# End-of-program handling of the prefetched per-layer small-weights load on the Activation queue of a two-layer hybrid attention trunk

A Trainium2 kernel in raw Bass, reviewed for correctness before it was run.

## The reference

~~~python
import math
import jax, jax.numpy as jnp
from jax import lax
import numpy as np
D_MODEL = 1024
BATCH = 1
SEQ = 256
DEPTH = 2
HEAD_DIM = 64
ROT_DIM = HEAD_DIM // 4
ROPE_THETA = 500000.0
EPS = 1e-6
NEG = -1e30
FORCE_SCORE = 1e9
Q_BLOCK = 128
DSA_HEADS = 8
DSA_WIDTH = DSA_HEADS * HEAD_DIM
DSA_KV_RANK = 128
IDX_HEADS = 4
IDX_DIM = 64
DSA_TOPK_MAX = 256
POOL_GROUPS = 4
POOL_WINDOWS = (2, 4, 8, 16)
POOL_WIDTH = 512
POOL_GDIM = POOL_WIDTH // POOL_GROUPS
NSA_HEADS = 8
NSA_KV_HEADS = 2
NSA_REP = NSA_HEADS // NSA_KV_HEADS
NSA_WIDTH = NSA_HEADS * HEAD_DIM
NSA_KV_COLS = 2 * NSA_KV_HEADS * HEAD_DIM
CMP_LEN = 32
CMP_STRIDE = 16
CMP_HIDDEN = 128
SEL_BLOCK = 64
SEL_N = 8
WINDOW = 256
D_FF = 2816
IN_SPLITS = (
    DSA_WIDTH,
    DSA_KV_RANK,
    IDX_HEADS * IDX_DIM,
    IDX_DIM,
    IDX_HEADS,
    POOL_WIDTH,
    NSA_WIDTH,
    NSA_KV_COLS,
    NSA_KV_COLS,
    NSA_KV_COLS,
    NSA_HEADS * 3,
    3 * D_MODEL,
)
N_IN = sum(IN_SPLITS)
kernel_name = "hybrid_dsa_pool_nsa_macaron"
def rms_norm(x, g):
    x32 = x.astype(jnp.float32)
    y = x32 * lax.rsqrt(jnp.mean(x32 * x32, axis=-1, keepdims=True) + EPS)
    return (y * g.astype(jnp.float32)).astype(x.dtype)
def swiglu(x, w_gate, w_up, w_down):
    return (jax.nn.silu(x @ w_gate) * (x @ w_up)) @ w_down
def rope_tables(positions):
    inv_freq = ROPE_THETA ** (-jnp.arange(0, ROT_DIM, 2, dtype=jnp.float32) / ROT_DIM)
    ang = positions.astype(jnp.float32)[..., None] * inv_freq
    return jnp.cos(ang), jnp.sin(ang)
def partial_rope(x, cos, sin):
    half = ROT_DIM // 2
    shape = cos.shape[:2] + (1,) * (x.ndim - 3) + (half,)
    c = cos.reshape(shape)
    s = sin.reshape(shape)
    x1 = x[..., :half].astype(jnp.float32)
    x2 = x[..., half:ROT_DIM].astype(jnp.float32)
    r1 = (x1 * c - x2 * s).astype(x.dtype)
    r2 = (x2 * c + x1 * s).astype(x.dtype)
    return jnp.concatenate([r1, r2, x[..., ROT_DIM:]], axis=-1)
def masked_softmax(s, mask):
    return jax.nn.softmax(jnp.where(mask, s.astype(jnp.float32), NEG), axis=-1)
def dsa_mixer(q, c_kv, iq, ik, iw, kv_norm, w_ukv, cos, sin):
    B, S = q.shape[:2]
    q = partial_rope(q.reshape(B, S, DSA_HEADS, HEAD_DIM), cos, sin) * (HEAD_DIM ** -0.5)
    kv = rms_norm(c_kv, kv_norm) @ w_ukv
    k = partial_rope(kv[..., :HEAD_DIM], cos, sin)
    v = kv[..., HEAD_DIM:]
    iq = partial_rope(iq.reshape(B, S, IDX_HEADS, IDX_DIM), cos, sin) * (IDX_DIM ** -0.5)
    ik = partial_rope(ik, cos, sin)
    iw = (iw * (IDX_HEADS ** -0.5)).astype(jnp.float32)
    top_k = min(DSA_TOPK_MAX, S // 4)
    key_pos = jnp.arange(S)
    gather = jax.vmap(lambda table, idx: table[idx])
    def block(q0):
        t = q0 + jnp.arange(Q_BLOCK)
        qb = lax.dynamic_slice_in_dim(q, q0, Q_BLOCK, axis=1)
        iqb = lax.dynamic_slice_in_dim(iq, q0, Q_BLOCK, axis=1)
        iwb = lax.dynamic_slice_in_dim(iw, q0, Q_BLOCK, axis=1)
        logits = jnp.einsum('bqhd,bsd->bqhs', iqb, ik).astype(jnp.float32)
        score = jnp.einsum('bqhs,bqh->bqs', jax.nn.relu(logits), iwb)
        score = jnp.where(key_pos[None, None, :] <= t[None, :, None], score, NEG)
        _, sel = lax.top_k(score, top_k)
        kg = gather(k, sel)
        vg = gather(v, sel)
        s = jnp.einsum('bqhd,bqkd->bhqk', qb, kg)
        p = masked_softmax(s, (sel <= t[None, :, None])[:, None])
        return jnp.einsum('bhqk,bqkd->bqhd', p.astype(vg.dtype), vg)
    out = lax.map(block, jnp.arange(S // Q_BLOCK) * Q_BLOCK)
    return out.transpose(1, 0, 2, 3, 4).reshape(B, S, DSA_WIDTH)
def pool_mixer(u, pool_w, pool_scale):
    B, S, _ = u.shape
    u32 = u.reshape(B, S, POOL_GROUPS, POOL_GDIM).astype(jnp.float32)
    csum = jnp.pad(jnp.cumsum(u32, axis=1), ((0, 0), (1, 0), (0, 0), (0, 0)))
    t = jnp.arange(S)
    pooled = []
    for g, w in enumerate(POOL_WINDOWS):
        lo = jnp.maximum(t + 1 - w, 0)
        cnt = (t + 1 - lo).astype(jnp.float32)
        win_sum = csum[:, 1:, g] - csum[:, lo, g]
        pooled.append(win_sum / cnt[None, :, None] - u32[:, :, g])
    pooled = jnp.stack(pooled, axis=2).astype(u.dtype)
    y = jnp.einsum('bsgc,gcd->bsgd', pooled, pool_w)
    return y.reshape(B, S, POOL_WIDTH) * pool_scale
def nsa_mixer(q, kv_cmp, kv_sel, kv_win, gates, cmp_pos, cmp_w1, cmp_w2, cos, sin):
    B, S = q.shape[:2]
    G, R = NSA_KV_HEADS, NSA_REP
    q = partial_rope(q.reshape(B, S, G, R, HEAD_DIM), cos, sin) * (HEAD_DIM ** -0.5)
    def split_kv(kv):
        kv = kv.reshape(B, S, 2, G, HEAD_DIM)
        return partial_rope(kv[:, :, 0], cos, sin), kv[:, :, 1]
    kc_tok, vc_tok = split_kv(kv_cmp)
    ks, vs = split_kv(kv_sel)
    kw, vw = split_kv(kv_win)
    n_cmp = (S - CMP_LEN) // CMP_STRIDE + 1
    cmp_start = jnp.arange(n_cmp) * CMP_STRIDE
    cmp_end = cmp_start + CMP_LEN - 1
    tok_idx = cmp_start[:, None] + jnp.arange(CMP_LEN)[None, :]
    def compress(x, pos, w1, w2):
        blocks = x[:, tok_idx] + pos[None, None, :, None, :]
        flat = blocks.transpose(0, 1, 3, 2, 4).reshape(B, n_cmp, G, CMP_LEN * HEAD_DIM)
        return jax.nn.gelu(flat @ w1) @ w2
    kc = compress(kc_tok, cmp_pos[0], cmp_w1[0], cmp_w2[0])
    vc = compress(vc_tok, cmp_pos[1], cmp_w1[1], cmp_w2[1])
    n_blk = S // SEL_BLOCK
    blk = jnp.arange(n_blk)
    sel_start = blk * SEL_BLOCK
    overlap = jnp.clip(jnp.minimum(cmp_end[:, None], sel_start[None, :] + SEL_BLOCK - 1)
                       - jnp.maximum(cmp_start[:, None], sel_start[None, :]) + 1, 0)
    cmp_to_sel = overlap.astype(jnp.float32) / CMP_LEN
    n_sel = min(SEL_N, n_blk)
    ks_g = ks.transpose(0, 2, 1, 3)
    vs_g = vs.transpose(0, 2, 1, 3)
    kw_pad = jnp.pad(kw, ((0, 0), (WINDOW, 0), (0, 0), (0, 0)))
    vw_pad = jnp.pad(vw, ((0, 0), (WINDOW, 0), (0, 0), (0, 0)))
    gate = jax.nn.sigmoid(gates.reshape(B, S, G, R, 3).astype(jnp.float32)).astype(q.dtype)
    gather = jax.vmap(jax.vmap(lambda table, idx: table[idx]))
    blk_off = jnp.arange(SEL_BLOCK)
    win_off = jnp.arange(WINDOW + Q_BLOCK) - WINDOW
    def block(q0):
        t = q0 + jnp.arange(Q_BLOCK)
        qb = lax.dynamic_slice_in_dim(q, q0, Q_BLOCK, axis=1)
        gb = lax.dynamic_slice_in_dim(gate, q0, Q_BLOCK, axis=1)
        s_c = jnp.einsum('bqgrd,bngd->bgrqn', qb, kc)
        m_c = cmp_end[None, :] <= t[:, None]
        p_c = masked_softmax(s_c, m_c) * jnp.any(m_c, axis=-1)[:, None]
        o_c = jnp.einsum('bgrqn,bngd->bqgrd', p_c.astype(vc.dtype), vc)
        imp = jnp.einsum('bgrqn,nj->bgqj', p_c, cmp_to_sel)
        forced = (blk[None, :] == 0) | (blk[None, :] == (t // SEL_BLOCK)[:, None])
        admissible = sel_start[None, :] <= t[:, None]
        imp = jnp.where(forced, FORCE_SCORE, jnp.where(admissible, imp, NEG))
        _, sel = lax.top_k(imp, n_sel)
        tok = (sel[..., None] * SEL_BLOCK + blk_off).reshape(B, G, Q_BLOCK, n_sel * SEL_BLOCK)
        k_s = gather(ks_g, tok)
        v_s = gather(vs_g, tok)
        s_s = jnp.einsum('bqgrd,bgqtd->bgrqt', qb, k_s)
        p_s = masked_softmax(s_s, (tok <= t[None, None, :, None])[:, :, None])
        o_s = jnp.einsum('bgrqt,bgqtd->bqgrd', p_s.astype(v_s.dtype), v_s)
        k_w = lax.dynamic_slice_in_dim(kw_pad, q0, WINDOW + Q_BLOCK, axis=1)
        v_w = lax.dynamic_slice_in_dim(vw_pad, q0, WINDOW + Q_BLOCK, axis=1)
        kpos = q0 + win_off
        diff = t[:, None] - kpos[None, :]
        m_w = (kpos[None, :] >= 0) & (diff >= 0) & (diff < WINDOW)
        s_w = jnp.einsum('bqgrd,bkgd->bgrqk', qb, k_w)
        p_w = masked_softmax(s_w, m_w)
        o_w = jnp.einsum('bgrqk,bkgd->bqgrd', p_w.astype(v_w.dtype), v_w)
        o = gb[..., 0:1] * o_c + gb[..., 1:2] * o_s + gb[..., 2:3] * o_w
        return o.reshape(B, Q_BLOCK, NSA_WIDTH)
    out = lax.map(block, jnp.arange(S // Q_BLOCK) * Q_BLOCK)
    return out.transpose(1, 0, 2, 3).reshape(B, S, NSA_WIDTH)
def setup_inputs(seed: int = 0) -> dict:
    key = jax.random.key(seed)
    ks = jax.random.split(key, 32)
    def nrm(k, shape, scale):
        return jax.random.normal(k, shape, jnp.float32) * scale
    def gain(k, shape):
        return 1.0 + 0.05 * jax.random.normal(k, shape, jnp.float32)
    L, D, F = DEPTH, D_MODEL, D_FF
    start = jax.random.randint(ks[1], (BATCH, 1), 0, 1024)
    positions = (start + jnp.arange(SEQ, dtype=jnp.int32)[None, :]).astype(jnp.int32)
    return {
        "x": nrm(ks[0], (BATCH, SEQ, D), 1.0),
        "positions": positions,
        "ffn1_norm": gain(ks[2], (L, D)),
        "ffn1_gate": nrm(ks[3], (L, D, F), D ** -0.5),
        "ffn1_up": nrm(ks[4], (L, D, F), D ** -0.5),
        "ffn1_down": nrm(ks[5], (L, F, D), F ** -0.5),
        "mix_norm": gain(ks[6], (L, D)),
        "w_in": nrm(ks[7], (L, D, N_IN), D ** -0.5),
        "dsa_kv_norm": gain(ks[8], (L, DSA_KV_RANK)),
        "dsa_w_ukv": nrm(ks[9], (L, DSA_KV_RANK, 2 * HEAD_DIM), DSA_KV_RANK ** -0.5),
        "pool_w": nrm(ks[10], (L, POOL_GROUPS, POOL_GDIM, POOL_GDIM), POOL_GDIM ** -0.5),
        "pool_scale": gain(ks[11], (L, POOL_WIDTH)),
        "nsa_cmp_pos": nrm(ks[12], (L, 2, CMP_LEN, HEAD_DIM), 0.02),
        "nsa_cmp_w1": nrm(ks[13], (L, 2, CMP_LEN * HEAD_DIM, CMP_HIDDEN), (CMP_LEN * HEAD_DIM) ** -0.5),
        "nsa_cmp_w2": nrm(ks[14], (L, 2, CMP_HIDDEN, HEAD_DIM), CMP_HIDDEN ** -0.5),
        "proj_a": nrm(ks[15], (L, DSA_WIDTH, D), DSA_WIDTH ** -0.5),
        "proj_b": nrm(ks[16], (L, POOL_WIDTH, D), POOL_WIDTH ** -0.5),
        "proj_c": nrm(ks[17], (L, NSA_WIDTH, D), NSA_WIDTH ** -0.5),
        "w_out": nrm(ks[18], (L, D, D), D ** -0.5),
        "ffn2_norm": gain(ks[19], (L, D)),
        "ffn2_gate": nrm(ks[20], (L, D, F), D ** -0.5),
        "ffn2_up": nrm(ks[21], (L, D, F), D ** -0.5),
        "ffn2_down": nrm(ks[22], (L, F, D), F ** -0.5),
        "final_norm": gain(ks[23], (D,)),
    }
def reference(x, positions, ffn1_norm, ffn1_gate, ffn1_up, ffn1_down, mix_norm, w_in,
              dsa_kv_norm, dsa_w_ukv, pool_w, pool_scale, nsa_cmp_pos, nsa_cmp_w1, nsa_cmp_w2,
              proj_a, proj_b, proj_c, w_out, ffn2_norm, ffn2_gate, ffn2_up, ffn2_down, final_norm):
    cos, sin = rope_tables(positions)
    offsets = [int(o) for o in np.cumsum(IN_SPLITS)[:-1]]
    for l in range(DEPTH):
        x = x + 0.5 * swiglu(rms_norm(x, ffn1_norm[l]), ffn1_gate[l], ffn1_up[l], ffn1_down[l])
        h = rms_norm(x, mix_norm[l])
        (a_q, a_ckv, a_iq, a_ik, a_iw, b_u, c_q, c_kv_cmp, c_kv_sel, c_kv_win, c_gate,
         merge_gate) = jnp.split(h @ w_in[l], offsets, axis=-1)
        y_a = dsa_mixer(a_q, a_ckv, a_iq, a_ik, a_iw, dsa_kv_norm[l], dsa_w_ukv[l], cos, sin)
        y_b = pool_mixer(b_u, pool_w[l], pool_scale[l])
        y_c = nsa_mixer(c_q, c_kv_cmp, c_kv_sel, c_kv_win, c_gate,
                        nsa_cmp_pos[l], nsa_cmp_w1[l], nsa_cmp_w2[l], cos, sin)
        g_a, g_b, g_c = jnp.split(jax.nn.sigmoid(merge_gate), 3, axis=-1)
        merged = g_a * (y_a @ proj_a[l]) + g_b * (y_b @ proj_b[l]) + g_c * (y_c @ proj_c[l])
        x = x + merged @ w_out[l]
        x = x + 0.5 * swiglu(rms_norm(x, ffn2_norm[l]), ffn2_gate[l], ffn2_up[l], ffn2_down[l])
    return rms_norm(x, final_norm)
_drawn_inputs = setup_inputs
def setup_inputs(seed=0):
    import zlib
    import numpy as np
    out = dict(_drawn_inputs(seed))
    spreads = {}
    factors = {'dsa_kv_norm': 4.217, 'nsa_cmp_pos': 8.0}
    for name, (base, spread) in spreads.items():
        noise = np.random.default_rng([zlib.crc32(name.encode()), seed]).standard_normal(out[name].shape)
        drawn = base * np.exp(spread * noise) if base else spread * noise
        out[name] = __import__('jax').numpy.asarray(drawn.astype(out[name].dtype))
    for name, factor in factors.items():
        out[name] = (out[name] * factor).astype(out[name].dtype)
    return out
~~~

## The kernel before

This version failed with a semaphore race:

~~~text
SemaphoreRace: The program ends on core 0 but no engine of the core is ordered after these semaphore increments. Wait for each on core 0 before the program ends (a plain Pool drain also waits for Pool's own DMAs):
  semaphore $109 small_in_sem: Activation (I-1080) (incremented it to 48)
~~~

Parts that the change does not touch are left out, as marked.

~~~python
from contextlib import ExitStack
import numpy as np
import concourse.bass as bass
from concourse import mybir
F32 = mybir.dt.float32
F32R = mybir.dt.float32r
I32 = mybir.dt.int32
ALU = mybir.AluOpType
ACT = mybir.ActivationFunctionType
AX = mybir.AxisListType
P = 128
L, S, D, F = 2, 256, 1024, 2816
TOKS = S // P
KT = D // P
HD, HALF_ROT = 64, 8
EPS = 1e-6
NEG = -1e30
TAKEN = -3e38
THETA = 500000.0
TOPK = min(256, S // 4)
N_CMP = (S - 32) // 16 + 1
WINDOWS = (2, 4, 8, 16)
UNIT = 2048
RING = 3
CREDIT = RING - 1
FCH = 256
FI = F // FCH
FFN_UNITS = 3 * FI
MIX_UNITS = 33
LAYER_UNITS = 2 * FFN_UNITS + MIX_UNITS
assert FFN_UNITS % RING == 0 and MIX_UNITS % RING == 0
PAD_UNITS = RING
C_CKV, C_IK, C_IW, C_GATE = 0, 128, 192, 196
C_S = 220
C_IQ, C_KVC, C_KVS, C_KVW, C_QN, C_QD, C_U = 220, 476, 732, 988, 1244, 1756, 2268
ZC = 2780
Z_CHUNKS = 6
CHUNKS = 12
W_G1, W_GM, W_G2, W_KVG, W_PSC, W_POS = 0, 8, 16, 24, 25, 29
W_UKV, W_POOL, W_W2 = 61, 189, 701
W_SMALL = 829
W1C = 2 * 16 * P
K_ID, K_CB, K_CMPB, K_VALID, K_BAND, K_FREQ = 0, 128, 384, 416, 418, 418 + 4 * 384
KC = K_FREQ + HALF_ROT
BATCHES = (
# ... lines 46 to 50 left out
NB = len(BATCHES)
LEAD = 2
# ... lines 53 to 73 left out
TURNS = turn_order()
TURN_AT = {n: i for i, n in enumerate(TURNS)}
PER_BANK = [len(TURNS[0::2]), len(TURNS[1::2])]
def trunk(nc, x_in, pos_in, stream, small_in, w1_in, const_in, final_in, out):
    ctx = ExitStack()
    with ctx:
        def sb(name, shape, dt=F32):
            return ctx.enter_context(nc.sbuf_tensor(name, shape, dt))
        def sem(name):
            return ctx.enter_context(nc.semaphore(name))
# ... lines 84 to 138 left out
        def bank(name):
            return ctx.enter_context(nc.psum_tensor(name, [P, 512], F32))
        G = [bank("G0"), bank("G1")]
        T = [bank("T0"), bank("T1")]
        SC = [bank("SC0"), bank("SC1")]
        O = [bank("O0"), bank("O1")]
        ACC = [[SC[0], SC[1]], [O[0], O[1]]]
# ... lines 146 to 151 left out
        pos_in_sem = sem("pos_in_sem")
        small_in_sem = sem("small_in_sem")
        w1_in_sem = sem("w1_in_sem")
        final_in_sem = sem("final_in_sem")
# ... lines 156 to 236 left out
        BY_TOK = [(0, 0), (0, 1), (1, 0), (1, 1)]
        BY_HALF = [(0, 0), (1, 0), (0, 1), (1, 1)]
        def lift_of(l, which):
            return l * 3 + which
        LIFT_ORDER = [BY_TOK, BY_TOK, BY_HALF]
        LIFT_GAIN = [W_G1, W_GM, W_G2]
        MERGED_ORDER = BY_HALF
# ... lines 244 to 307 left out
        def _(act):
# ... lines 309 to 320 left out
            def lift(l, which):
                v = lift_of(l, which)
                if which == 0:
                    act.wait_ge(small_in_sem, (l + 1) * 16)
                for j, (tok, half) in enumerate(LIFT_ORDER[which]):
                    act.wait_ge(xt_filled, v * 4 + j + 1)
# ... lines 327 to 340 left out
            def ffn(l, occ):
# ... lines 342 to 365 left out
                else:
                    act.dma_start(
                        small[:, :], small_in[bass.ds(l + 1, 1), :, :].rearrange("l p n -> p (l n)")
                    ).then_inc(small_in_sem, 16)
                swish(o * FI, 0, None)
                split(l, at, 3)
                swish(o * FI, 1, l * LAYER_UNITS + (at + 1))
                split(l, at, 4)
                with act.Fori(1, FI) as i:
                    g = o * FI + i
                    swish(g, 0, None)
                    turn_h(g)
                    split_in_loop(l, i, at, 2)
                    swish(g, 1, l * LAYER_UNITS + i * RING + at)
                    split_in_loop(l, i, at, 3)
                    split_in_loop(l, i, at, 4)
                turn_h(o * FI + FI)
                split(l, at, 3 * FI + 2)
            def mixer(l):
                at = FFN_UNITS
                lift(l, 1)
                act.wait_ge(rstd_done, lift_of(l, 1) + 1)
                def drain_z(c, tok):
                    wait_g(act, l, 2 * c + tok)
                    lo, hi = (0, C_S) if c == 0 else (C_S + (c - 1) * 512, C_S + c * 512)
                    act.activation(
                        z[:, tok, lo:hi], G[tok][:, 0 : hi - lo], ACT.Copy, scale=rs[:, tok : tok + 1]
                    ).then_inc(gz_drained, 1)
                def drain_gate(c, tok):
                    wait_g(act, l, 2 * c + tok)
                    o = (c - Z_CHUNKS) * 512
                    act.activation(
                        gates[:, tok, o : o + 512], G[tok][:, :], ACT.Tanh, scale=rs_half[:, tok : tok + 1]
                    ).then_inc(gz_drained, 1)
                def drain(name, dst, src, **kw):
                    act.wait_ge(t_filled, filled(l, name))
                    mark_drained(act.activation(dst, src, kw.pop("func", ACT.Copy), **kw), name)
                def relu(qt):
                    n = P * (qt + 1)
                    act.wait_ge(s_filled, l * (NB + 2) + qt + 1)
                    if qt:
                        act.wait_ge(index_summed, l * 2 + 1)
                    rl = sm[:, 0 : 4 * n].rearrange("p (a b n) -> p a b n", a=2, b=2)
                    for half in range(2):
                        ins = act.activation(
                            rl[:, :, half, :], SC[half][:, 0 : 2 * n].rearrange("p (a n) -> p a n", a=2),
                            ACT.Relu, scale=1.0 / 16,
                        )
                    ins.then_inc(s_drained, 1)
                def exps(b):
                    n, nh = keys_of(b), heads_of(b)
                    w = 16 if n == N_CMP else n
                    act.wait_ge(negmax_done, l * NB + b + 1)
                    if b:
                        act.wait_ge(t_filled, filled(l, turn_names(b - 1)[-1]))
                    for hh in range(nh):
                        ins = act.activation(
                            probs[:, hh * w : hh * w + n], sm[:, hh * w : hh * w + n], ACT.Exp,
                            scale=0.125, bias=negmax[:, hh : hh + 1], accum_out=sums[b % 2][:, hh : hh + 1],
                        )
                    ins.then_inc(exp_done, 1)
                def drain_probs(b):
                    if b:
                        act.wait_ge(o_filled, l * NB + b)
                    rows = N_CMP if BATCHES[b][0] == "cmp" else P
                    for j, name in enumerate(turn_names(b)):
                        n = len(turns_of(b)[j])
                        drain(
                            name, pT[0:rows, 4 * j : 4 * j + n, :].rearrange("p b q -> p (b q)"),
                            turn_bank(name)[0:rows, 0 : n * P],
                        )
                def split_y(name, dst, ks):
                    tok = int(name[-1]) if name[:2] in ("yc", "ya") else MERGED_ORDER[int(name[-1])][0]
                    act.wait_ge(t_filled, filled(l, name))
                    act.activation(
                        dst[:, ks : ks + 4, tok * P : (tok + 1) * P],
                        turn_bank(name)[:, :].rearrange("p (k t) -> p k t", k=4), ACT.Copy,
                    ).then_inc(t_hi_done, 1)
                drain_z(0, 0)
                drain_z(0, 1)
                act.wait_ge(gz_drained, l * 24 + 2)
                for tok in range(TOKS):
                    if tok:
                        act.wait_ge(kv_squares, l * 2 + 1)
                    act.activation(
                        probs[:, 0:P], z[:, tok, C_CKV : C_CKV + P], ACT.Square, accum_out=sskv[:, tok : tok + 1]
                    ).then_inc(kv_squares, 1)
                act.activation(sig[:, :, :], z[:, :, C_GATE : C_GATE + 24], ACT.Tanh, scale=0.5).then_inc(gate_tanh, 1)
                split(l, at, 3)
                drain_z(1, 0)
                drain("ckv", ckvT[:, :], turn_bank("ckv")[:, 0:S], scale=small[:, W_KVG : W_KVG + 1])
                drain_z(1, 1)
                split(l, at, 4)
                split(l, at, 5)
                drain_z(2, 0)
                drain("ik", ikT[:, :], turn_bank("ik")[:, 0:S])
                drain("iq", iqT[:, :, :].rearrange("p a t -> p (a t)"), turn_bank("iq")[:, :])
                split(l, at, 6)
                drain_z(2, 1)
                drain("kd", kdT[:, :], turn_bank("kd")[:, 0:S])
                relu(0)
                split(l, at, 7)
                drain_z(3, 0)
                kvc = turn_bank("kvc")[:, :].rearrange("p (y t) -> p y t", y=2)
                act.wait_ge(t_filled, filled(l, "kvc"))
                act.activation(kvcT[0:HD, 0:4:2, :], kvc[0:HD], ACT.Copy)
                drain("kvc", kvcT[0:HD, 1:4:2, :], kvc[HD:P])
                wait_drained(act, l, "kvc")
                act.dma_start(kvcT[HD:P, :, 0 : S - 1], kvcT[0:HD, :, 1:S]).then_inc(shifted, 16)
                relu(1)
                split(l, at, 8)
                drain_z(3, 1)
                drain("ksw", kswT[:, :, :].rearrange("p a t -> p (a t)"), turn_bank("ksw")[:, :])
                split(l, at, 9)
                drain_z(4, 0)
                for j in range(2):
                    drain(
                        f"qn{j}", qnT[:, 2 * j : 2 * j + 2, :].rearrange("p a t -> p (a t)"),
                        turn_bank(f"qn{j}")[:, :],
                    )
                split(l, at, 10)
                drain_z(4, 1)
                act.wait_ge(gelu_inner, l + 1)
                act.activation(gel[:, 3, :, :], gel[:, 2, :, :], ACT.Tanh, scale=0.7978845608028654).then_inc(
                    gelu_tanh, 1
                )
                split(l, at, 11)
                drain_z(5, 0)
                for j in range(2):
                    drain(
                        f"qd{j}", qdT[:, 2 * j : 2 * j + 2, :].rearrange("p a t -> p (a t)"),
                        turn_bank(f"qd{j}")[:, :],
                    )
                exps(0)
                split(l, at, 12)
                drain_z(5, 1)
                act.wait_ge(t_filled, filled(l, "cmpo"))
                act.activation(kcT[:, 0:N_CMP], turn_bank("cmpo")[:, 0:N_CMP], ACT.Copy, scale=0.5)
                drain(
                    "cmpo", vc[0:N_CMP, :, :].rearrange("p g d -> p (g d)"), turn_bank("cmpo")[0:N_CMP, 64:192],
                    scale=0.5,
                )
                drain_probs(0)
                exps(1)
                split(l, at, 13)
                for k in range(12):
                    c, tok = Z_CHUNKS + k // 2, k % 2
                    if tok:
                        split(l, at, 2 * c + 2)
                    drain_gate(c, tok)
                    drain_probs(k + 1)
                    if k + LEAD < NB:
                        exps(k + LEAD)
                    if k < 2:
                        drain(
                            f"band{k}", pooledT[:, 2 * k : 2 * k + 2, :].rearrange("p g t -> p (g t)"),
                            turn_bank(f"band{k}")[:, :],
                        )
                    elif k < 4:
                        name = f"yb{k - 2}"
                        act.wait_ge(t_filled, filled(l, name))
                        for g in range(2):
                            gg = 2 * (k - 2) + g
                            ins = act.activation(
                                ybhi[:, gg, :], turn_bank(name)[:, g * S : (g + 1) * S], ACT.Copy,
                                scale=small[:, W_PSC + gg : W_PSC + gg + 1],
                            )
                        ins.then_inc(t_hi_done, 1)
                    if tok:
                        split(l, at, 2 * c + 3)
                for j in range(2):
                    split_y(f"yc{j}", xhi, 0)
                split(l, at, 26)
                drain_probs(13)
                split(l, at, 27)
                split(l, at, 28)
                split(l, at, 29)
                for j in range(2):
                    split_y(f"ya{j}", xhi, 4)
                split(l, at, 30)
                split(l, at, 31)
                for j, (tok, half) in enumerate(MERGED_ORDER):
                    split_y(f"mg{j}", xhi, 4 * half)
                for u in range(32, 36):
                    split(l, at, u)
            act.dma_start(small[:, :], small_in[0, :, :]).then_inc(small_in_sem, 16)
            act.nop().then_inc(hi_done, CREDIT)
            act.wait_ge(trig_arg, 1)
            act.activation(ang[:, 3, :, :], ang[:, 0, :, :], ACT.Sin)
            act.activation(ang[:, 4, :, :], ang[:, 1, :, :], ACT.Sin).then_inc(trig_done, 1)
            for u in range(RING):
                act.wait_ge(raw_in[u], 16)
                act.wait_ge(unit_used, u)
                act.activation(whi[u][:, :], raw[u][:, :], ACT.Copy).then_inc(hi_done, 1)
            with act.Fori(0, L) as l:
                ffn(l, 0)
                mixer(l)
                ffn(l, 1)
            act.wait_ge(x_up, 4 * (3 * L + 1))
            squares(3 * L)
        @block.vector
        def _(dve):
            steps = Steps(dve, dve_step)
            def subtract_hi(s):
                dve.tensor_tensor(
                    wlo[s][:, :], raw[s][:, :], whi[s][:, :].bitcast(F32), ALU.subtract
                ).then_inc(lo_done, 1)
            def split(l, at, u):
                n = at + u
                dve.wait_ge(hi_done, l * LAYER_UNITS + n + 1 + CREDIT)
                subtract_hi(n % RING)
            def split_in_loop(l, i, at, u):
                n = at + u
                dve.wait_ge(hi_done, l * LAYER_UNITS + i * RING + n + 1 + CREDIT)
                subtract_hi(n % RING)
            def rsqrt(sumsq, m, mh, r, a, b, n):
                then = steps.then
                then(dve.tensor_scalar(m, sumsq, 1.0 / n, EPS, ALU.mult, ALU.add))
                dve.tensor_scalar(r.bitcast(I32), m.bitcast(I32), -0.5, float(0x5F3759DF), ALU.mult, ALU.add)
                then(dve.tensor_scalar(mh, m, -0.5, None, ALU.mult))
                for _ in range(4):
                    then(dve.tensor_tensor(a, r, r, ALU.mult))
                    then(dve.tensor_tensor(b, a, mh, ALU.mult))
                    then(dve.scalar_tensor_tensor(r, b, 1.5, r, ALU.add, ALU.mult))
            def lift(l, which):
                v = lift_of(l, which)
                if which == 0:
                    dve.wait_ge(small_in_sem, (l + 1) * 16)
                for j, (tok, half) in enumerate(LIFT_ORDER[which]):
                    dve.wait_ge(xhi_done, v * 16 + j * 4 + 4)
                    for k in range(4):
                        g = LIFT_GAIN[which] + half * 4 + k
                        kt, sl = half * 4 + k, slice(tok * P, (tok + 1) * P)
                        dve.scalar_tensor_tensor(
                            xlo[:, kt, sl], T[j % 2][:, k * P : (k + 1) * P], small[:, g : g + 1],
                            xhi[:, kt, sl].bitcast(F32), ALU.mult, ALU.subtract,
                        ).then_inc(xlo_done, 1)
                root_mean_square(v * 2 + 2)
                dve.tensor_scalar(rs_half, rs, 0.5, None, ALU.mult)
                dve.tensor_tensor(rs_sq, rs, rs, ALU.mult).then_inc(rstd_done, 1)
            def root_mean_square(count):
                dve.wait_ge(squares_done, count)
                rsqrt(ss, ms, msh, rs, t0, t1, D)
            def ffn(l, occ):
                o = l * 2 + occ
                at = occ * (FFN_UNITS + MIX_UNITS)
                lift(l, 2 * occ)
                def swiglu(g, tok, chain):
                    dve.wait_ge(tanh_done, g * 2 + tok + 1)
                    chain(dve.scalar_tensor_tensor(h[:, tok, :], tg[:, tok, :], 1.0, G[tok][:, 0:FCH], ALU.add, ALU.mult))
                    dve.scalar_tensor_tensor(
                        h[:, tok, :], h[:, tok, :], rs_sq[:, tok : tok + 1], G[tok][:, FCH : 2 * FCH], ALU.mult, ALU.mult
                    ).then_inc(h_done, 1)
                def turn_h(n):
                    dve.wait_ge(ht_hi_done, n)
                    dve.tensor_tensor(
                        hTlo[:, :, :].rearrange("p k t -> p (k t)"), T[0][:, :],
                        hThi[:, :, :].rearrange("p k t -> p (k t)").bitcast(F32), ALU.subtract,
                    ).then_inc(ht_lo_done, 1)
                steps.restart()
                dve.wait_ge(rstd_done, lift_of(l, 2 * occ) + 1)
                swiglu(o * FI, 0, steps.then)
                split(l, at, 3)
                swiglu(o * FI, 1, steps.then)
                split(l, at, 4)
                with dve.Fori(1, FI) as i:
                    steps.restart()
                    g = o * FI + i
                    dve.wait_ge(ht_filled, g)
                    swiglu(g, 0, steps.then)
                    turn_h(g)
                    split_in_loop(l, i, at, 2)
                    swiglu(g, 1, steps.then)
                    split_in_loop(l, i, at, 3)
                    split_in_loop(l, i, at, 4)
                turn_h(o * FI + FI)
                for tok in range(TOKS):
                    if tok:
                        dve.wait_ge(unit_used, unit_value(l, at + FFN_UNITS - 1))
                    else:
                        dve.wait_ge(acc_done, o + 1)
                    for half in range(2):
                        sl = slice(half * 512, half * 512 + 512)
                        dve.scalar_tensor_tensor(
                            x[:, tok, sl], ACC[tok][half][:, :], 0.25, x[:, tok, sl], ALU.mult, ALU.add
                        ).then_inc(x_up, 1)
                split(l, at, 3 * FI + 2)
                steps.restart()
            def mixer(l):
                at = FFN_UNITS
                then = steps.then
                lift(l, 1)
                def index_scores(qt):
                    n = P * (qt + 1)
                    dve.wait_ge(s_drained, l * (NB + 2) + qt + 1)
                    w = work[:, qt, 0:n]
                    for hh in range(4):
                        r = sm[:, hh * n : (hh + 1) * n]
                        iw = z[:, qt, C_IW + hh : C_IW + hh + 1]
                        if hh == 0:
                            then(dve.tensor_scalar(w, r, iw, None, ALU.mult))
                        else:
                            ins = dve.scalar_tensor_tensor(w, r, iw, w, ALU.mult, ALU.add)
                            if hh == 3:
                                ins.then_inc(index_summed, 1)
                                dve.wait_ge(index_summed, l * 2 + qt + 1)
                            else:
                                then(ins)
                    then(dve.tensor_tensor(w, w, const[:, K_CB + S - n : K_CB + S], ALU.add))
                def topk_round():
                    for qt in range(2):
                        ins = dve.max(top8[:, qt, :], work[:, qt, 0 : P * (qt + 1)])
                    then(ins)
                    for qt in range(2):
                        w = work[:, qt, 0 : P * (qt + 1)]
                        ins = dve.match_replace(w, top8[:, qt, :], w, TAKEN)
                    then(ins)
                def selection_bias():
                    for qt in range(2):
                        w = work[:, qt, 0 : P * (qt + 1)]
                        ins = dve.tensor_scalar(w, w, 0.5 * TAKEN, NEG, ALU.is_ge, ALU.mult)
                    then(ins)
                    for qt in range(2):
                        n = P * (qt + 1)
                        w = work[:, qt, 0:n]
                        ins = dve.tensor_tensor(w, w, const[:, K_CB + S - n : K_CB + S], ALU.min)
                    then(ins)
                def mask_and_max(b):
                    kind, qt, _ = BATCHES[b]
                    n, nh = keys_of(b), heads_of(b)
                    w = 16 if kind == "cmp" else n
                    if kind == "cmp":
                        bias = const[:, K_CMPB + 16 * qt : K_CMPB + 16 * qt + n]
                    elif kind == "dsa":
                        bias = work[:, qt, 0:n]
                    else:
                        bias = const[:, K_CB + S - n : K_CB + S]
                    dve.wait_ge(s_filled, l * (NB + 2) + b + 3)
                    if b:
                        dve.wait_ge(exp_done, l * NB + b)
                    dve.memset(unread, 0.0)
                    for hh in range(nh):
                        ins = dve.tensor_tensor_reduce(
                            sm[:, hh * w : hh * w + n], SC[hh % 2][:, (hh // 2) * n : (hh // 2 + 1) * n], bias,
                            1.0, -3.4e38, ALU.add, ALU.max, rowmax[:, hh : hh + 1],
                        )
                    ins.then_inc(s_drained, 1)
                    dve.wait_ge(s_drained, l * (NB + 2) + b + 3)
                    dve.tensor_scalar(negmax[:, 0:nh], rowmax[:, 0:nh], -0.125, None, ALU.mult).then_inc(negmax_done, 1)
                def drain_o(b):
                    kind, qt, g = BATCHES[b]
                    nh = heads_of(b)
                    f = fac[:, 0:nh]
                    dve.wait_ge(exp_done, l * NB + b + 1)
                    then(dve.reciprocal(f, sums[b % 2][:, 0:nh]))
                    if kind != "dsa":
                        j = ("cmp", "sel", "win").index(kind)
                        gate = sig[:, qt, 8 * j + 4 * g : 8 * j + 4 * g + nh]
                        if kind == "cmp":
                            then(dve.scalar_tensor_tensor(
                                f, f, const[:, K_VALID + qt : K_VALID + qt + 1], gate, ALU.mult, ALU.mult))
                        else:
                            then(dve.tensor_tensor(f, f, gate, ALU.mult))
                    dve.wait_ge(o_filled, l * NB + b + 1)
                    src = O[b % 2][:, 0 : nh * HD].rearrange("p (h d) -> p h d", d=HD)
                    fb = f.unsqueeze(2).to_broadcast([P, nh, HD])
                    branch = 0 if kind == "dsa" else 1
                    dst = y[:, qt, branch, 256 * g : 256 * g + nh * HD].rearrange("p (h d) -> p h d", d=HD)
                    if kind in ("dsa", "sel"):
                        dve.tensor_tensor(dst, src, fb, ALU.mult).then_inc(o_drained, 1)
                    else:
                        tmp = oacc[:, 0 : nh * HD].rearrange("p (h d) -> p h d", d=HD)
                        dve.tensor_tensor(tmp, src, fb, ALU.mult).then_inc(o_drained, 1)
                        dve.wait_ge(o_drained, l * NB + b + 1)
                        ins = dve.tensor_tensor(dst, dst, tmp, ALU.add)
                        if kind == "cmp":
                            ins.then_inc(y_done, 1)
                        else:
                            then(ins)
                def split_y(name, n_hi, dst_hi, dst_lo, ks):
                    tok = int(name[-1]) if name[:2] in ("yc", "ya") else MERGED_ORDER[int(name[-1])][0]
                    dve.wait_ge(t_hi_done, l * 10 + n_hi)
                    sl = slice(tok * P, (tok + 1) * P)
                    mark_drained(dve.tensor_tensor(
                        dst_lo[:, ks : ks + 4, sl], turn_bank(name)[:, :].rearrange("p (k t) -> p k t", k=4),
                        dst_hi[:, ks : ks + 4, sl].bitcast(F32), ALU.subtract), name)
                def gated(b_, branch, half, tok):
                    f = 24 + 4 * b_ + 2 * half + tok
                    wait_g(dve, l, f)
                    if b_ == 0 and half == 0:
                        dve.wait_ge(gz_drained, l * 24 + 24)
                    own = gates[:, tok, branch * D + half * 512 : branch * D + half * 512 + 512]
                    total = gates[:, tok, D + half * 512 : D + half * 512 + 512]
                    dve.scalar_tensor_tensor(own, own, 1.0, G[tok][:, :], ALU.add, ALU.mult).then_inc(gp_drained, 1)
                    dve.wait_ge(gp_drained, l * 12 + f - 24 + 1)
                    if b_:
                        ins = dve.tensor_tensor(total, total, own, ALU.add)
                        if b_ == 2:
                            ins.then_inc(merged_done, 1)
                        else:
                            then(ins)
# ... lines 767 to 1233 left out
IN_SPLITS = (512, 128, 256, 64, 4, 512, 512, 256, 256, 256, 24, 3072)
PAIRED = [0, 4, 1, 5, 2, 6, 3, 7]
# ... lines 1236 to 1291 left out
def kernel(x, positions, ffn1_norm, ffn1_gate, ffn1_up, ffn1_down, mix_norm, w_in,
# ... lines 1293 to 1328 left out
    for name, v in arrays.items():
        arrays[name] = v = np.ascontiguousarray(v)
        args.append(nc.dram_tensor(name, v.shape, mybir.dt.from_np(v.dtype), kind="ExternalInput").ap())
    args.append(nc.dram_tensor("out", (S, D), F32, kind="ExternalOutput").ap())
# ... lines 1333 to 1336 left out
~~~

## The change

The Activation engine loads the packed small weights (norm gains, pool and compression weights) once before the layer loop and then prefetches the next layer's pack inside each layer's second feed-forward block. The prefetch in the last layer has no later layer to consume it. Activation therefore waits for its completion after the final squares, so that every increment of `small_in_sem` is observed before the program ends.

~~~diff
--- before.py
+++ after.py
@@ -562,8 +562,9 @@
                 mixer(l)
                 ffn(l, 1)
             act.wait_ge(x_up, 4 * (3 * L + 1))
             squares(3 * L)
+            act.wait_ge(small_in_sem, (L + 1) * 16)
         @block.vector
         def _(dve):
             steps = Steps(dve, dve_step)
             def subtract_hi(s):
~~~

## The check

The check is the build for the chip, then a run in the instruction-level simulator with its race detector on. The run must end, and the outputs must be finite and agree with the reference within bounds. The ways it can end:

A. it passes
B. a data race: two accesses to the same memory (SBUF, PSUM or DRAM) that nothing orders, a PSUM bank conflict among them
C. a semaphore race: a wait that different increments can meet, or an increment or clear that is not ordered with a wait and can change what the wait sees
D. deadlock or hang: instructions wait on each other for ever, whether the build finds the cycle, the simulator stops, or the run times out
E. NaN or inf turns up in an output or on the way
F. wrong values: finite, but they differ from the reference by more than the check allows
G. a read of memory that was never written or still holds another tile's data, or an access out of bounds
H. the build refuses the kernel: no space, an operand or instruction that the hardware rules do not allow, or a check of the builder such as low-precision accumulation
I. the chip stops the program with an error

## The review, before the run

**Increment count.** `small_in_sem` gets 16 from the load before the loop, `act.dma_start(small[:, :], small_in[0, :, :])`. It gets 16 more from the `else` branch in `ffn`, which appears to be the `occ == 1` arm, so once per trip of `act.Fori(0, L)`. With L = 2 the values are 16, 32 and 48. The tool message confirms this: "incremented it to 48". The new wait is `(L + 1) * 16` = 48, which is exactly the final value. A larger value would hang and a smaller one would leave the last increment unobserved.

**Can other increments meet the wait?** The Trainium skill's DMA page warns that two DMAs in flight on one semaphore can satisfy a wait together. Here `lift(l, 0)` waits `(l + 1) * 16`: 16 in layer 0, 32 in layer 1. Load 1 has therefore landed before load 2 is issued in `ffn(0, 1)`. Load 2 has landed before load 3 is issued in `ffn(1, 1)`. Only load 3 can move the semaphore from 32 to 48, so the wait has one meaning.

**Deadlock.** The new wait is the last statement of Activation's block. `squares(3 * L)`, which feeds the final norm, is issued before it, so no other engine's input is held back. Load 3 sits on Activation's own queue, far earlier in program order, and depends on nothing that follows. No cycle is possible.

**Which engine waits.** The message asks for some engine of the core to be ordered after the increment. Activation's explicit `wait_ge` does that. The message named only `small_in_sem`, so no other semaphore was reported as unobserved at the end.

**Reuse of `small`.** Load 3 overwrites the gains while nothing later needs them. `W_G2` is read in `lift(l, 2)` by Activation and Vector; `W_KVG`, `W_PSC` and the matrices belong to the mixer. The guard between Vector's lift reads and the prefetch lies in lines left out. The change does not touch that order, and the previous run got to the end-of-program report without a data race being named. The last transfer's write to SBUF is now also ordered before the end.

**Bounds.** The last trip reads `small_in[bass.ds(l + 1, 1)]` at l = 1, which is index 2. The host array must hold L + 1 packs. The packing code is hidden, but the earlier run performed the same read and completed its increment, so an access outside the tensor should already have been reported. The contents of pack 2 reach no result: `final_in` is a separate input.

**Numerics in view.** The feed-forward result carries `0.25`, which is the half of the tanh form of silu times the half residual, with `rs_sq` covering both projections. Relu scale `1/16` equals 64^-0.5 times 4^-0.5. `exps` uses scale 0.125 and bias −0.125·max. `selection_bias` turns taken entries into 0 and the rest into −1e30, then takes `min` with the causal bias. Early rows that pick masked keys are thus still masked. Fully masked compressed rows give a finite softmax and are zeroed through `K_VALID`. With S = 256 all four selection blocks are chosen and the window covers all keys, so plain causal bias is right for both. The hi/lo operand splits protect the top-64 choice from rounding.

**Least trust.** The end-of-program report may have stopped the previous run before its outputs were compared. Wrong values from the hidden matmul or packing code therefore cannot be excluded by that run. The changed line itself closes completely.

Chances: A 85%, B 3%, C 3%, D 1%, E 1%, F 5%, G 1%, H 1%, I 0%.

Forecast: A

## The result

The version passed the check.

## Why

The two runs differ in one line, `act.wait_ge(small_in_sem, (L + 1) * 16)`. Without it the check stopped on the end-of-program report. With it the check passed. The report named one semaphore, `small_in_sem`, at value 48, and the new line waits for that value.

**The count.** Activation issues `act.dma_start(small[:, :], small_in[0, :, :]).then_inc(small_in_sem, 16)` before the loop. It issues the prefetch of pack `l + 1` in `ffn`, in an `else` arm whose condition is left out. With L = 2, one prefetch per trip gives 16 + 2 · 16 = 48, which agrees with "incremented it to 48".

The consumers shown wait for 16 and 32. Both `lift` functions wait for `(l + 1) * 16` when `which == 0`, so l = 0 asks for 16 and l = 1 asks for 32. The load issued in the trip l = 1 has no such consumer, and that is the increment the report named.

Two slips in the number would undo the fix. A final wait for `L * 16` = 32 is already met in trip l = 1 and would leave the increment to 48 unordered. A wait for 64 would never be met. Neither was run.

**One meaning per wait.** Activation's own `lift(l, 0)`, whose call is among the lines left out, waits for the load it needs before the same engine issues the next prefetch later in that trip. At most one load on this semaphore is in flight at a time, so 48 can only mean that the third load has finished. Two loads outstanding together would let increments of the later one help meet the wait for the earlier.

**Place.** In code order the third load is issued inside `act.Fori(0, L)`, and the wait stands after the loop and after `squares(3 * L)`. The engine that waits is the one that issued the load, and the load needs nothing behind the wait. The same constant placed in the loop body would stop trip l = 0, because the third load is issued only in trip l = 1. That was not run.

**Data in `small`.** The last load overwrites all of `small`. Activation's last `lift` very likely comes before it, but that call is among the lines left out. The new line does not order that write against the earlier Vector reads. Whatever does so lies in lines left out, and the pass shows that the detector found nothing there.

**Bounds.** In trip l = 1 the prefetch reads `small_in[bass.ds(l + 1, 1), :, :]`, which is index 2. The packing code is left out. The pass shows the read was accepted.

**Not settled.** The evidence does not show what pack 2 contains, how close the outputs came to their bounds, or whether dropping the last prefetch would also have passed. That last variant was not run.

## On a chip

No run on a chip is shown. The wait itself rests on firm ground, since the Trainium skill's DMA page says that only the full increment of 16 means all data has landed. Among what stays open is the arithmetic: the skill's ScalarE page measures `exp` up to 165 ULP off on inputs in [1, 2), and nothing shown says how closely the simulator models the `Exp`, `Tanh` and `Sin` tables used here.

## The review in hindsight

The forecast was right. The deciding step was the count of 16, 32 and 48 against the waits `(l + 1) * 16`, together with the check that "Only load 3 can move the semaphore from 32 to 48". That showed both why the earlier version was reported and why the new wait is neither too low nor too high. Placing the load before the wait on the same queue closed the question of a hang at the new wait.

The review said the earlier run "got to the end-of-program report without a data race being named" and counted this toward the safety of overwriting `small`. A run that stops on its first report need not have had its outputs compared. The review made that reservation for output values under "Least trust". The pass, not the earlier report, is what settles those.

## What to carry to other kernels

When a loop prefetches for its next trip and nothing skips the prefetch in the last trip, that trip issues a load that no trip consumes. Count its semaphore to the final value, and check that some engine waits for exactly that value before the program ends (for Pool's own DMAs a plain Pool drain also serves). Then check that, wherever a wait is meant for one of its loads before the last, earlier waits keep only one load on that semaphore in flight, because increments of a later DMA can help satisfy a wait meant for an earlier one.
